# A change to a kernel

A Trainium2 kernel in Tile. Each change is traced through the code before it is run; then its result is given, and at the end why.

## The inputs

From the reference program:

~~~python
D_MODEL = 1024
BATCH = 1
SEQ = 512
DEPTH = 1
D_MIX = D_MODEL
MLA_HEADS = 4
QK_NOPE_DIM = 128
QK_ROPE_DIM = 64
QK_HEAD_DIM = QK_NOPE_DIM + QK_ROPE_DIM
V_HEAD_DIM = 128
Q_LORA_RANK = 256
KV_LORA_RANK = 128
ROPE_THETA = 10000.0
ATTN_Q_BLOCK = 128
MLA_WIDTH = MLA_HEADS * V_HEAD_DIM
SG_HEADS = 4
SG_HEAD_DIM = 128
SG_WIDTH = SG_HEADS * SG_HEAD_DIM
SG_CHUNK = 128
IN_COLS = Q_LORA_RANK + KV_LORA_RANK + QK_ROPE_DIM + 2 * SG_WIDTH
PEER_HEADS = 8
PEER_N_KEYS = 128
PEER_N_EXPERTS = PEER_N_KEYS * PEER_N_KEYS
PEER_TOPK = 16
PEER_QUERY_DIM = 256
PEER_HALF_DIM = PEER_QUERY_DIM // 2
PEER_TOKEN_BLOCK = 128
N_MOD = 6
EPS = 1e-6
kernel_name = "hymba_mla_gmlp_peer_adaln_encoder"
_drawn_inputs = setup_inputs
def setup_inputs(seed: int = 0) -> dict:
    key = jax.random.key(seed)
    ks = jax.random.split(key, 26)
    nrm = lambda k, shape, s: jax.random.normal(k, shape, jnp.float32) * s
    gain = lambda k, shape: 1.0 + 0.02 * jax.random.normal(k, shape, jnp.float32)
    L = DEPTH
    positions = (jnp.arange(SEQ, dtype=jnp.int32)[None, :]
                 + jax.random.randint(ks[2], (BATCH, 1), 0, 1024, dtype=jnp.int32))
    return {
        "x": nrm(ks[0], (BATCH, SEQ, D_MODEL), 1.0),
        "c": nrm(ks[1], (BATCH, D_MODEL), 1.0),
        "positions": positions,
        "w_ada": nrm(ks[3], (L, D_MODEL, N_MOD * D_MODEL), 0.5 * D_MODEL ** -0.5),
        "b_ada": nrm(ks[4], (L, N_MOD * D_MODEL), 0.02),
        "g_norm1": gain(ks[5], (L, D_MODEL)),
        "w_in": nrm(ks[6], (L, D_MODEL, IN_COLS), D_MODEL ** -0.5),
        "g_q_a": gain(ks[7], (L, Q_LORA_RANK)),
        "w_uq": nrm(ks[8], (L, Q_LORA_RANK, MLA_HEADS * QK_HEAD_DIM), Q_LORA_RANK ** -0.5),
        "g_kv_a": gain(ks[9], (L, KV_LORA_RANK)),
        "w_ukv": nrm(ks[10], (L, KV_LORA_RANK, MLA_HEADS * (QK_NOPE_DIM + V_HEAD_DIM)), KV_LORA_RANK ** -0.5),
        "g_sg": gain(ks[11], (L, SG_WIDTH)),
        "w_sg": nrm(ks[12], (L, SG_HEADS, SG_CHUNK, SG_CHUNK), SG_CHUNK ** -0.5),
        "b_sg": 1.0 + nrm(ks[13], (L, SG_HEADS, SG_CHUNK), 0.1),
        "g_attn_out": gain(ks[14], (L, MLA_WIDTH)),
        "g_sg_out": gain(ks[15], (L, SG_WIDTH)),
        "w_o": nrm(ks[16], (L, D_MIX, D_MODEL), D_MIX ** -0.5),
        "g_norm2": gain(ks[17], (L, D_MODEL)),
        "w_peer_q": nrm(ks[18], (L, D_MODEL, PEER_HEADS * PEER_QUERY_DIM), D_MODEL ** -0.5),
        "peer_keys": nrm(ks[19], (L, PEER_HEADS, 2, PEER_N_KEYS, PEER_HALF_DIM), PEER_HALF_DIM ** -0.5),
        "peer_u": nrm(ks[20], (L, PEER_N_EXPERTS, D_MODEL), D_MODEL ** -0.5),
        "peer_v": nrm(ks[21], (L, PEER_N_EXPERTS, D_MODEL), PEER_HEADS ** -0.5),
        "g_final": gain(ks[22], (D_MODEL,)),
    }
def setup_inputs(seed=0):
    import zlib
    import numpy as np
    out = dict(_drawn_inputs(seed))
    spreads = {}
    factors = {'g_norm1': 7.572,
     'g_q_a': 8.0,
     'g_kv_a': 8.0,
     'g_sg': 142.685,
     'b_sg': 29.864,
     'g_attn_out': 21.407,
     'g_sg_out': 51.919,
     'g_norm2': 26.112,
     'g_final': 23.003}
    for name, (base, spread) in spreads.items():
        noise = np.random.default_rng([zlib.crc32(name.encode()), seed]).standard_normal(out[name].shape)
        drawn = base * np.exp(spread * noise) if base else spread * noise
        out[name] = __import__('jax').numpy.asarray(drawn.astype(out[name].dtype))
    for name, factor in factors.items():
        out[name] = (out[name] * factor).astype(out[name].dtype)
    return out
~~~

## The kernel

This version passes the check below.

~~~python
from contextlib import ExitStack
import numpy as np
import concourse.bass as bass
import concourse.tile as tile
from concourse import mybir
from concourse._compat import with_exitstack
F32 = mybir.dt.float32
F32R = mybir.dt.float32r
BF16 = mybir.dt.bfloat16
I32 = mybir.dt.int32
U32 = mybir.dt.uint32
AF = mybir.ActivationFunctionType
ALU = mybir.AluOpType
AX = mybir.AxisListType
PSUM = bass.MemoryType.PSUM
P = 128
D = 1024
T = 512
NB = 4
KD = 8
H = 4
PH = 8
K = 16
NS = PH * K
ND = 3
TD = ND * P
GB = 3
NE = 128
AHEAD = 30
AHEAD_Q = 14
GE = 4
TC = 32
NTC = TD // TC
STAIR = ((0, 1, 16, 0), (1, 3, 8, 16), (4, 4, 4, 40), (8, 8, 1, 56))
NC = 64
SCALE = 192.0 ** -0.5
EPS = 1e-6
NEG = -3.0e38
TWO_PI = 6.283185307179586
MAGIC = 12582912.0
C1 = 6.28125
C2 = float(np.float32(TWO_PI - 6.28125))
C3 = float(np.float32(TWO_PI - 6.28125 - float(np.float32(TWO_PI - 6.28125))))
HALF_PI = 1.5707963267948966
PI_LO = 3.1415925
@with_exitstack
def tile_kernel(ctx: ExitStack, tc: tile.TileContext, a: dict, out: bass.AP):
    nc = tc.nc
    ctx.enter_context(nc.allow_low_precision("float32 products as sums of exact float32r parts"))
    def pool(st, name, side=None, space=None):
        kw = {} if space is None else {"space": space}
        return st.enter_context(tc.tile_pool(name=name, bufs=1, side=side, reuse_waits="tile", **kw))
    cp = pool(ctx, "const")
    def const(name, shape, src=None, q=None):
        t = cp.tile(shape, F32, name=name)
        if src is not None:
            (q or nc.gpsimd).dma_start(t, src)
        return t
    def split_into(hi, lo, src, eng=None):
        nc.scalar.copy(hi, src)
        (eng or nc.vector).tensor_sub(lo, src, hi.bitcast(F32))
    def mm3(o, l, r, first, last):
        (lh, ll), (rh, rl) = l, r
        nc.tensor.matmul(o, lhsT=lh, rhs=rh, start=first, stop=False)
        nc.tensor.matmul(o, lhsT=lh, rhs=rl, start=False, stop=False)
        nc.tensor.matmul(o, lhsT=ll, rhs=rh, start=False, stop=last)
    ct = const("ct", [P, KD], a["cT"], nc.sync)
    ident = const("ident_s", [P, P], a["ident"])
    iota = const("iota_s", [P, P], a["iota"])
    bada = const("bada_s", [P, 48], a["b_adaT"])
    g1c = const("g1c", [P, KD], a["g1T"])
    g2c = const("g2c", [P, KD], a["g2T"])
    cqg = const("cqg", [P, 3], a["glatT"])
    bsg = const("bsg_s", [P, H], a["bsgT"])
    freq = const("freq_s", [P, 2], a["freq"])
    ones = const("ones", [P, P])
    nc.gpsimd.memset(ones, 1.0)
    nhalf = const("nhalf", [P, 8])
    nc.gpsimd.memset(nhalf, -0.5)
    halfpi = const("halfpi", [P, 1])
    nc.gpsimd.memset(halfpi, HALF_PI)
    csil = const("csil", [P, KD])
    nc.scalar.activation(csil, ct, AF.Silu)
    gate2 = const("gate2", [P, D])
    x2d = tc.dram_tile([T, D], F32, name="x2d")
    gd = tc.dram_tile([NE // GE, P, NTC, GE, TC], F32, name="gd")
    def rstd_of(ss, n, tag):
        w = ss.shape[-1]
        ms = cp.tile([P, w], F32, name=f"{tag}_ms", tag="rs_ms", bufs=2)
        nc.vector.tensor_scalar(ms, ss, 1.0 / n, EPS, op0=ALU.mult, op1=ALU.add)
        r = cp.tile([P, w], F32, name=f"{tag}_r", tag="rs_r", bufs=6)
        nc.gpsimd.tensor_tensor(r, ms, nhalf[:, :w], op=ALU.pow)
        return r
    right = ExitStack()
    with ExitStack() as fr:
        ps = pool(fr, "ps", space=PSUM)
        B = pool(fr, "B")
        def acc_ps(name):
            return ps.tile([P, 512], F32, name=name, tag="acc", bufs=4)
        def tr_ps(name):
            return ps.tile([P, 512], F32, name=name, tag="tr", bufs=2)
        xs = []
        for b in range(NB):
            t = B.tile([P, D], F32, name=f"x{b}", tag=f"y{b}")
            nc.scalar.dma_start(t, a["x"][b * P:(b + 1) * P, :])
            xs.append(t)
        def mod_group(g):
            acc = B.tile([P, D], F32, name=f"macc{g}", tag="macc")
            for c in range(KD):
                if g < 2:
                    w = M0.tile([P, D], F32, name=f"wada{g}_{c}", tag="wada0", bufs=10)
                    q = nc.sync
                else:
                    w = B.tile([P, D], F32, name=f"wada{g}_{c}", tag="wada", bufs=3)
                    q = nc.gpsimd
                q.dma_start(w, a["w_ada"][c * P:(c + 1) * P, g * D:(g + 1) * D])
                if c == 0:
                    nc.vector.tensor_scalar_mul(acc, w, csil[:, 0:1])
                else:
                    nc.vector.scalar_tensor_tensor(acc, w, csil[:, c:c + 1], acc,
                                                   op0=ALU.mult, op1=ALU.add)
            return acc
        def mod_cols(g):
            acc = mod_group(g)
            p = ps.tile([P, 512], F32, name=f"mcol{g}", tag="mod", bufs=1)
            for j in range(KD):
                nc.tensor.matmul(p[:, j:j + 1], lhsT=acc[:, j * P:(j + 1) * P],
                                 rhs=ones[:, 0:1], start=True, stop=True)
            m = cp.tile([P, KD], F32, name=f"mcolb{g}")
            nc.vector.tensor_add(m, p[:, :KD], bada[:, g * KD:(g + 1) * KD])
            return m
        def mod_scale(g, gcol):
            m = mod_cols(g)
            nc.vector.scalar_tensor_tensor(m, m, 1.0, gcol, op0=ALU.add, op1=ALU.mult)
            return m
        def mod_row(g, row):
            nc.gpsimd.dma_start(row, a["b_ada"][:, g * D:(g + 1) * D].partition_broadcast(P))
            acc = mod_group(g)
            for hf in range(2):
                p = ps.tile([P, 512], F32, name=f"mrow{g}_{hf}", tag="mod", bufs=1)
                sl = slice(hf * 512, (hf + 1) * 512)
                nc.tensor.matmul(p, lhsT=ones, rhs=acc[:, sl], start=True, stop=True)
                nc.vector.tensor_add(row[:, sl], row[:, sl], p)
        def sumsq(src, dst, name):
            w = src.shape[-1]
            sq = B.tile([P, D], BF16, name=name, tag="sq", bufs=1)
            nc.scalar.activation(sq[:, :w], src, AF.Square, accum_out=dst)
        def affine(j, t, p, scol, shcol):
            if j % 2:
                nc.scalar.activation(t, p, AF.Identity, scale=scol[:, j:j + 1], bias=shcol[:, j:j + 1])
            else:
                nc.vector.tensor_scalar(t, p, scol[:, j:j + 1], shcol[:, j:j + 1], op0=ALU.mult, op1=ALU.add)
        def normed_T(src, scol, shcol, dhi, dlo, tag, post=None):
            ss = cp.tile([P, NB], F32, name=f"ss_{tag}")
            for b in range(NB):
                sumsq(src[b], ss[:, b:b + 1], f"sq_{tag}{b}")
            r = rstd_of(ss, D, tag)
            for b in range(NB):
                nc.vector.tensor_scalar_mul(src[b], src[b], r[:, b:b + 1])
            for j in range(KD):
                p = (tr_ps if j % 3 == 2 else acc_ps)(f"trx_{tag}{j}")
                for b in range(NB):
                    nc.tensor.transpose(p[:, b * P:(b + 1) * P], src[b][:, j * P:(j + 1) * P], ident)
                t = B.tile([P, T], F32, name=f"nt_{tag}{j}", tag="nt", bufs=2)
                affine(j, t, p, scol, shcol)
                split_into(dhi[:, j, :], dlo[:, j, :], t)
                if post is not None:
                    post(j, t)
        def load_w(name, src, c0, w):
            res = []
            for kh in range(2):
                raw = B.tile([P, 4, 512], F32, name=f"{name}{kh}r", tag="wr", bufs=2)
                nc.sync.dma_start(
                    raw[:, :, :w],
                    src[kh * 512:(kh + 1) * 512, c0:c0 + w].rearrange("(c p) n -> p c n", p=P))
                hi = B.tile([P, 4, 512], F32R, name=f"{name}{kh}h", tag="wh", bufs=2)
                lo = B.tile([P, 4, 512], F32R, name=f"{name}{kh}l", tag="wl", bufs=2)
                split_into(hi[:, :, :w], lo[:, :, :w], raw[:, :, :w])
                res.append((hi, lo))
            return res
        def proj(name, w, actT, evac):
            pss = [acc_ps(f"{name}{b}") for b in range(NB)]
            for kh in range(2):
                hi, lo = w[kh]
                for b in range(NB):
                    for c in range(4):
                        j = kh * 4 + c
                        bs = slice(b * P, (b + 1) * P)
                        mm3(pss[b], (actT[0][:, j, bs], actT[1][:, j, bs]), (hi[:, c, :], lo[:, c, :]),
                            j == 0, j == KD - 1)
            for b in range(NB):
                evac(b, pss[b])
        m0_st = ExitStack()
        M0 = pool(m0_st, "M0", side="right")
        s1 = mod_scale(1, g1c)
        sh1 = mod_cols(0)
        hT = [B.tile([P, KD, T], F32R, name=f"hT{i}", tag=f"hT{i}") for i in range(2)]
        normed_T(xs, s1, sh1, hT[0], hT[1], "n1")
        m0_st.close()
        qkv_st = ExitStack()
        Q = pool(qkv_st, "QKV", side="right")
        qnh, qnl = [Q.tile([P, H, T], F32R, name=f"qn{i}") for i in "hl"]
        knh, knl = [Q.tile([P, H, T], F32R, name=f"kn{i}") for i in "hl"]
        vv = Q.tile([P, NB, 512], F32, name="vv")
        kr = Q.tile([P, T], F32, name="kr")
        qr = [Q.tile([P, T], F32, name=f"qr{i}") for i in range(2)]
        with ExitStack() as s1st:
            S = pool(s1st, "S1")
            lat = S.tile([P, NB, 384], F32, name="lat")
            lss = S.tile([P, 2, NB], F32, name="lss")
            perm = S.tile([P, P], F32, name="perm_s")
            nc.gpsimd.dma_start(perm, a["perm"])
            wuq = S.tile([P, 2, 768], F32, name="wuq_s")
            wukv = S.tile([P, 1024], F32, name="wukv_s")
            posi = S.tile([P, T], I32, name="posi", tag="t0")
            nc.gpsimd.dma_start(posi, a["positions"].partition_broadcast(P))
            ang = S.tile([P, T], F32, name="ang", tag="t1")
            nc.vector.tensor_copy(ang, posi)
            nc.vector.tensor_scalar_mul(ang, ang, freq[:, 0:1])
            rn = S.tile([P, T], F32, name="rn", tag="t2")
            nc.vector.tensor_scalar(rn, ang, 1.0 / TWO_PI, MAGIC, op0=ALU.mult, op1=ALU.add)
            nc.vector.tensor_scalar_add(rn, rn, -MAGIC)
            for cst in (C1, C2, C3):
                nc.vector.scalar_tensor_tensor(ang, rn, -cst, ang, op0=ALU.mult, op1=ALU.add)
            nc.vector.tensor_scalar(ang, ang, PI_LO, -PI_LO, op0=ALU.min, op1=ALU.max)
            sin = S.tile([P, T], F32, name="sin")
            cos = S.tile([P, T], F32, name="cos")
            nc.scalar.activation(rn, ang, AF.Abs)
            nc.scalar.activation(sin, ang, AF.Sin, scale=freq[:, 1:2])
            nc.scalar.activation(cos, rn, AF.Sin, scale=-1.0, bias=halfpi[:, 0:1])
            def rope_from(p, o, name):
                raw = S.tile([P, T], F32, name=f"{name}_raw", tag="t1")
                nc.scalar.copy(raw, p)
                sw = tr_ps(f"{name}_sw")
                nc.tensor.matmul(sw, lhsT=perm, rhs=raw, start=True, stop=True)
                t = S.tile([P, T], F32, name=f"{name}_t", tag="t2")
                nc.vector.tensor_mul(t, sw, sin)
                nc.vector.tensor_mul(o, raw, cos)
                nc.vector.tensor_add(o, o, t)
            wl = load_w("wl", a["w_in"], 0, 512)
            nc.sync.dma_start(wuq, a["w_uq"].rearrange("(c p) n -> p c n", p=P))
            nc.sync.dma_start(wukv, a["w_ukv"])
            pss = [acc_ps(f"lat{b}") for b in range(NB)]
            pk = ps.tile([P, 512], F32, name="krp", tag="oacc", bufs=1)
            for kh in range(2):
                hi, lo = wl[kh]
                for b in range(NB):
                    for c in range(4):
                        j = kh * 4 + c
                        bs = slice(b * P, (b + 1) * P)
                        mm3(pss[b][:, :384], (hT[0][:, j, bs], hT[1][:, j, bs]),
                            (hi[:, c, :384], lo[:, c, :384]), j == 0, j == KD - 1)
                for c in range(4):
                    j = kh * 4 + c
                    mm3(pk, (hi[:, c, 384:], lo[:, c, 384:]), (hT[0][:, j, :], hT[1][:, j, :]),
                        j == 0, j == KD - 1)
            for b in range(NB):
                p = pss[b]
                sumsq(p[:, :256], lss[:, 0, b:b + 1], f"sql{b}")
                sumsq(p[:, 256:384], lss[:, 1, b:b + 1], f"sqk{b}")
                nc.vector.tensor_copy(lat[:, b, :], p[:, :384])
            rope_from(pk, kr, "kr")
            rq = rstd_of(lss[:, 0, :], 256, "rq")
            rkv = rstd_of(lss[:, 1, :], 128, "rkv")
            cT = S.tile([P, 3, T], F32, name="cT_s")
            for b in range(NB):
                nc.vector.tensor_scalar_mul(lat[:, b, :256], lat[:, b, :256], rq[:, b:b + 1])
                nc.vector.tensor_scalar_mul(lat[:, b, 256:], lat[:, b, 256:], rkv[:, b:b + 1])
            for j in range(3):
                p = tr_ps(f"trl{j}")
                for b in range(NB):
                    nc.tensor.transpose(p[:, b * P:(b + 1) * P], lat[:, b, j * P:(j + 1) * P], ident)
                nc.scalar.activation(cT[:, j, :], p, AF.Copy, scale=cqg[:, j:j + 1])
            for i in range(2):
                p = acc_ps(f"qr{i}")
                for c in range(2):
                    nc.tensor.matmul(p, lhsT=wuq[:, c, 512 + i * P:512 + (i + 1) * P], rhs=cT[:, c, :],
                                     start=c == 0, stop=c == 1)
                rope_from(p, qr[i], f"qr{i}")
            for h in range(H):
                p = acc_ps(f"qn{h}")
                for c in range(2):
                    nc.tensor.matmul(p, lhsT=wuq[:, c, h * P:(h + 1) * P], rhs=cT[:, c, :],
                                     start=c == 0, stop=c == 1)
                split_into(qnh[:, h, :], qnl[:, h, :], p)
                p = acc_ps(f"kn{h}")
                nc.tensor.matmul(p, lhsT=wukv[:, h * P:(h + 1) * P], rhs=cT[:, 2, :], start=True, stop=True)
                split_into(knh[:, h, :], knl[:, h, :], p)
            for b in range(NB):
                p = acc_ps(f"v{b}")
                nc.tensor.matmul(p, lhsT=cT[:, 2, b * P:(b + 1) * P], rhs=wukv[:, 512:], start=True, stop=True)
                nc.scalar.copy(vv[:, b, :], p)
        S = pool(fr, "S2")
        gsg = S.tile([P, 512], F32, name="gsg_s")
        nc.gpsimd.dma_start(gsg, a["g_sg"].partition_broadcast(P))
        wsg = S.tile([P, H, P], F32, name="wsg_s")
        nc.gpsimd.dma_start(wsg, a["w_sgT"])
        yss = cp.tile([P, 2, NB], F32, name="yss")
        vss = cp.tile([P, NB], F32, name="vss")
        yn = [B.tile([P, D], F32, name=f"yn{b}", tag=f"y{b}") for b in range(NB)]
        gate1 = S.tile([P, D], F32, name="gate1")
        go = S.tile([P, D], F32, name="go_s")
        nc.gpsimd.dma_start(go, a["g_out"].partition_broadcast(P))
        wv = load_w("wv", a["w_in"], 1024, 512)
        def evac_v(b, p):
            nc.scalar.activation(yn[b][:, :512], p, AF.Gelu)
            sumsq(yn[b][:, :512], vss[:, b:b + 1], f"sqv{b}")
        proj("vp", wv, hT, evac_v)
        mod_row(2, gate1)
        sh2 = mod_cols(3)
        s2 = mod_scale(4, g2c)
        mod_row(5, gate2)
        wu = load_w("wu", a["w_in"], 512, 512)
        proj("up", wu, hT, lambda b, p: nc.scalar.activation(yn[b][:, 512:], p, AF.Gelu))
        rv = rstd_of(vss, 512, "rv")
        vns = {}
        def vnorm(b):
            vns[b] = S.tile([P, 512], F32, name=f"vn{b}", tag="vn", bufs=2)
            nc.vector.scalar_tensor_tensor(vns[b], yn[b][:, :512], rv[:, b:b + 1], gsg,
                                           op0=ALU.mult, op1=ALU.mult)
        def mix(b):
            vn = vns.pop(b)
            p = acc_ps(f"mix{b}")
            for h in range(H):
                nc.tensor.matmul(p[:, h * P:(h + 1) * P], lhsT=wsg[:, h, :],
                                 rhs=vn[:, h * P:(h + 1) * P], start=True, stop=True)
            for h in range(H):
                o = yn[b][:, 512 + h * P:512 + (h + 1) * P]
                nc.vector.scalar_tensor_tensor(o, p[:, h * P:(h + 1) * P], bsg[:, h:h + 1], o,
                                               op0=ALU.add, op1=ALU.mult)
            sumsq(yn[b][:, 512:], yss[:, 1, b:b + 1], f"sqy{b}")
        def attend(b):
            bs = slice(b * P, (b + 1) * P)
            oacc = ps.tile([P, 512], F32, name=f"o{b}", tag="oacc", bufs=1)
            rs = S.tile([P, H], F32, name=f"rs{b}", tag="rs", bufs=2)
            for h in range(H):
                p = acc_ps(f"s{b}_{h}")
                mm3(p, (qnh[:, h, bs], qnl[:, h, bs]), (knh[:, h, :], knl[:, h, :]), True, False)
                r0 = (h % 2) * 64
                nc.tensor.matmul(p, lhsT=qr[h // 2][r0:r0 + 64, bs], rhs=kr[r0:r0 + 64, :],
                                 start=False, stop=True)
                mx = S.tile([P, 1], F32, name=f"mx{b}_{h}", tag="mx", bufs=4)
                nc.vector.reduce_max(mx, p, axis=AX.X)
                nc.vector.tensor_scalar_mul(mx, mx, -SCALE)
                pe = S.tile([P, T], F32, name=f"pe{b}_{h}", tag="pe", bufs=2)
                nc.scalar.activation(pe, p, AF.Exp, scale=SCALE, bias=mx, accum_out=rs[:, h:h + 1])
                pt = tr_ps(f"pt{b}_{h}")
                for c in range(NB):
                    nc.tensor.transpose(pt[:, c * P:(c + 1) * P], pe[:, c * P:(c + 1) * P], ident)
                pts = S.tile([P, T], F32, name=f"pts{b}_{h}", tag="pts", bufs=2)
                nc.vector.tensor_copy(pts, pt)
                for c in range(NB):
                    nc.tensor.matmul(oacc[:, h * P:(h + 1) * P], lhsT=pts[:, c * P:(c + 1) * P],
                                     rhs=vv[:, c, h * P:(h + 1) * P], start=c == 0, stop=c == NB - 1)
            nc.vector.reciprocal(rs, rs)
            for h in range(H):
                sl = slice(h * P, (h + 1) * P)
                nc.vector.tensor_scalar_mul(yn[b][:, sl], oacc[:, sl], rs[:, h:h + 1])
            sumsq(yn[b][:, :512], yss[:, 0, b:b + 1], f"sqa{b}")
        yT = [B.tile([P, KD, T], F32R, name=f"yT{i}", tag=f"hT{i}") for i in range(2)]
        def finish(b, g):
            sl = slice(g * 512, (g + 1) * 512)
            r = rstd_of(yss[:, g, b:b + 1], 512, f"ry{b}{g}")
            t = B.tile([P, T], F32, name=f"nt_y{b}{g}", tag="nt", bufs=2)
            nc.vector.scalar_tensor_tensor(t, yn[b][:, sl], r, go[:, sl], op0=ALU.mult, op1=ALU.mult)
            p = tr_ps(f"try{b}{g}")
            for j in range(4):
                nc.tensor.transpose(p[:, j * P:(j + 1) * P], t[:, j * P:(j + 1) * P], ident)
            js, bs = slice(g * 4, g * 4 + 4), slice(b * P, (b + 1) * P)
            split_into(yT[0][:, js, bs], yT[1][:, js, bs], p.rearrange("p (j t) -> p j t", t=P))
        vnorm(0)
        vnorm(1)
        attend(0)
        attend(1)
        for b in range(NB):
            mix(b)
            if b < 2:
                vnorm(b + 2)
            finish(b, 1)
            if b < 2:
                finish(b, 0)
        for b in (2, 3):
            attend(b)
            finish(b, 0)
        qkv_st.close()
        X = pool(right, "X2", side="right")
        x2 = [X.tile([P, D], F32, name=f"x2_{b}") for b in range(NB)]
        for b in range(NB):
            nc.scalar.dma_start(x2[b], a["x"][b * P:(b + 1) * P, :])
        for hf in range(2):
            sl = slice(hf * 512, (hf + 1) * 512)
            wo = load_w(f"wo{hf}", a["w_o"], hf * 512, 512)
            def evac_o(b, p):
                t = B.tile([P, T], F32, name=f"yg{hf}_{b}", tag="nt", bufs=2)
                nc.vector.tensor_mul(t, p, gate1[:, sl])
                nc.vector.tensor_add(x2[b][:, sl], x2[b][:, sl], t)
            proj(f"yo{hf}", wo, yT, evac_o)
        ss2 = cp.tile([P, NB], F32, name="ss2")
        for b in range(NB):
            nc.scalar.dma_start(x2d[b * P:(b + 1) * P, :], x2[b])
            sumsq(x2[b], ss2[:, b:b + 1], f"sq2{b}")
        r2 = [rstd_of(ss2[:, b:b + 1], D, f"n2{b}") for b in range(NB)]
    pp = pool(ctx, "persist")
    h2T = [pp.tile([P, KD, T], F32R, name=f"h2T{i}") for i in range(2)]
    h2g = pp.tile([P, D], F32, name="h2g")
    i1a = pp.tile([P, NB, PH, K], F32, name="i1a")
    i2a = pp.tile([P, NB, PH, K], F32, name="i2a")
    sca = pp.tile([P, NB, PH, K], F32, name="sca")
    gts = pp.tile([P, NB, PH, K], F32, name="gts")
    idx = pp.tile([P, NS], I32, name="idx")
    actg = pp.tile([P, NS], F32, name="actg")
    wg = pp.tile([P, NS], F32, name="wg")
    psa = pool(ctx, "psa", space=PSUM)
    up = pool(ctx, "upool")
    ar = pool(ctx, "aring")
    a_tiles = {}
    def a_load(e):
        raw = up.tile([P, KD, P], F32, name=f"u{e}r", tag="ur", bufs=3)
        nc.sync.dma_start(raw, a["u_t"][e])
        hi = up.tile([P, KD, P], F32R, name=f"u{e}h", tag="uh", bufs=2)
        lo = up.tile([P, KD, P], F32R, name=f"u{e}l", tag="ul", bufs=2)
        split_into(hi, lo, raw, nc.gpsimd if e < AHEAD else None)
        return hi, lo
    def a_mm(e, p, hl, c):
        mm3(p[:, :TD], (hl[0][:, c, :], hl[1][:, c, :]), (h2T[0][:, c, :TD], h2T[1][:, c, :TD]),
            c == 0, c == KD - 1)
    def a_psum(e):
        return psa.tile([P, 512], F32, name=f"pa{e}", tag="pa", bufs=2)
    def a_gelu(e, p):
        t = ar.tile([P, TD], F32, name=f"a{e}", tag="a", bufs=AHEAD + 1)
        nc.scalar.activation(t, p[:, :TD], AF.Gelu)
        a_tiles[e] = t
    def dense_a(e):
        hl = a_load(e)
        p = a_psum(e)
        for c in range(KD):
            a_mm(e, p, hl, c)
        a_gelu(e, p)
    with ExitStack() as qs:
        psq = pool(qs, "psq", space=PSUM)
        W = pool(qs, "wqp")
        def q_ps(name):
            return psq.tile([P, 512], F32, name=name, tag="q", bufs=6)
        pg = None
        for b in range(NB):
            nc.vector.tensor_scalar_mul(x2[b], x2[b], r2[b])
        pgs = [q_ps(f"h2gp{i}") for i in range(2)]
        for j in range(KD):
            p = q_ps(f"trx2{j}")
            for b in range(NB):
                nc.tensor.transpose(p[:, b * P:(b + 1) * P], x2[b][:, j * P:(j + 1) * P], ident)
            t = W.tile([P, T], F32, name=f"nt2_{j}", tag="qT", bufs=3)
            affine(j, t, p, s2, sh2)
            split_into(h2T[0][:, j, :], h2T[1][:, j, :], t)
            nc.tensor.transpose(pgs[j // 4][:, (j % 4) * P:(j % 4 + 1) * P], t[:, GB * P:(GB + 1) * P], ident)
        for i in range(2):
            nc.scalar.copy(h2g[:, i * 512:(i + 1) * 512], pgs[i])
        right.close()
        R = pool(qs, "route")
        keys = R.tile([P, 2 * PH, P], F32, name="keys_s")
        nc.gpsimd.dma_start(keys, a["keysT"])
        iota_b = R.tile([P, K], BF16, name="iota_b")
        nc.vector.tensor_copy(iota_b, iota[:, :K])
        wq = {}
        def load_wq(i):
            raw = W.tile([P, KD, P], F32, name=f"wq{i}r", tag="wqr", bufs=3)
            nc.sync.dma_start(raw, a["w_peer_q"][i])
            hi = W.tile([P, KD, P], F32R, name=f"wq{i}h", tag="wqh", bufs=2)
            lo = W.tile([P, KD, P], F32R, name=f"wq{i}l", tag="wql", bufs=2)
            split_into(hi, lo, raw, nc.gpsimd)
            wq[i] = (hi, lo)
        load_wq(0)
        load_wq(1)
        scores = {}
        def score(h):
            s_sb = R.tile([P, NB, 2, P], F32, name=f"s{h}", tag="s_sb", bufs=3)
            for f in range(2):
                i = 2 * h + f
                p = q_ps(f"q{i}")
                hi, lo = wq.pop(i)
                for j in range(KD):
                    mm3(p, (hi[:, j, :], lo[:, j, :]), (h2T[0][:, j, :], h2T[1][:, j, :]),
                        j == 0, j == KD - 1)
                if i + 2 < 2 * PH:
                    load_wq(i + 2)
                qT = W.tile([P, T], F32, name=f"qT{i}", tag="qT", bufs=3)
                nc.scalar.copy(qT, p)
                p = q_ps(f"sc{i}")
                for b in range(NB):
                    nc.tensor.matmul(p[:, b * P:(b + 1) * P], lhsT=qT[:, b * P:(b + 1) * P],
                                     rhs=keys[:, i, :], start=True, stop=True)
                nc.scalar.copy(s_sb[:, :, f, :], p.rearrange("p (b n) -> p b n", n=P))
            scores[h] = s_sb
        ahead = 0
        score(0)
        for h in range(PH):
            if h + 1 < PH:
                score(h + 1)
            while ahead < (h + 1) * AHEAD_Q // PH:
                dense_a(ahead)
                ahead += 1
            s_sb = scores.pop(h)
            v12 = R.tile([P, NB, 2, K], F32, name=f"v12_{h}", tag="v12", bufs=2)
            i12 = R.tile([P, NB, 2, K], U32, name=f"i12_{h}", tag="i12", bufs=2)
            for b in range(NB):
                for f in range(2):
                    sv = s_sb[:, b, f, :]
                    v = v12[:, b, f, :]
                    ix = i12[:, b, f, :]
                    tmp = R.tile([P, P], F32, name=f"tmp{h}{b}{f}", tag="tmp", bufs=2)
                    nc.vector.max(v[:, 0:8], sv)
                    nc.vector.max_index(ix[:, 0:8], v[:, 0:8], sv)
                    nc.vector.match_replace(tmp, v[:, 0:8], sv, NEG)
                    nc.vector.max(v[:, 8:16], tmp)
                    nc.vector.max_index(ix[:, 8:16], v[:, 8:16], tmp)
            cand = R.tile([P, NB, NC], F32, name=f"cd{h}", tag="cand", bufs=2)
            for r0, nr, ncol, p0 in STAIR:
                sh = [P, NB, nr, ncol]
                nc.vector.tensor_tensor(
                    cand[:, :, p0:p0 + nr * ncol].rearrange("p b (i j) -> p b i j", j=ncol),
                    v12[:, :, 0, r0:r0 + nr].unsqueeze(3).to_broadcast(sh),
                    v12[:, :, 1, :ncol].unsqueeze(2).to_broadcast(sh), op=ALU.add)
            ci = R.tile([P, NB, K], U32, name=f"ci{h}", tag="ci", bufs=2)
            for b in range(NB):
                cf = cand[:, b]
                cand2 = R.tile([P, NC], F32, name=f"ce{h}{b}", tag="cand2", bufs=2)
                sc = sca[:, b, h, :]
                nc.vector.max(sc[:, 0:8], cf)
                nc.vector.max_index(ci[:, b, 0:8], sc[:, 0:8], cf)
                nc.vector.match_replace(cand2, sc[:, 0:8], cf, NEG)
                nc.vector.max(sc[:, 8:16], cand2)
                nc.vector.max_index(ci[:, b, 8:16], sc[:, 8:16], cand2)
            rt_ = lambda n, dt=F32: R.tile([P, NB, K], dt, name=f"{n}{h}", tag=n, bufs=2)
            t3, t2 = rt_("t3", U32), rt_("t2", U32)
            nc.vector.tensor_single_scalar(t3, ci, 3, op=ALU.logical_shift_right)
            nc.vector.tensor_single_scalar(t2, ci, 2, op=ALU.logical_shift_right)
            row, st = rt_("row"), rt_("rst")
            rcf = R.tile([P, 2, NB, K], BF16, name=f"rcf{h}", tag="rcf", bufs=2)
            nc.vector.scalar_tensor_tensor(row, t3, 5.0, t2, op0=ALU.add, op1=ALU.max)
            nc.vector.scalar_tensor_tensor(row, row, 42.0, ci, op0=ALU.add, op1=ALU.max)
            nc.vector.tensor_scalar(row, row, -48.0, 0.0, op0=ALU.add, op1=ALU.max)
            nc.vector.tensor_copy(rcf[:, 0], row)
            nc.vector.tensor_scalar(st, row, 7.0, 8.0, op0=ALU.mult, op1=ALU.add)
            nc.vector.scalar_tensor_tensor(st, row, 15.0, st, op0=ALU.mult, op1=ALU.min)
            u = rt_("ru")
            nc.vector.tensor_scalar(u, row, 3.0, 24.0, op0=ALU.mult, op1=ALU.add)
            nc.vector.scalar_tensor_tensor(st, u, 48.0, st, op0=ALU.min, op1=ALU.min)
            nc.vector.tensor_add(st, st, row)
            nc.vector.tensor_sub(rcf[:, 1], ci, st)
            i12f = R.tile([P, NB, 2, K], BF16, name=f"i12f{h}", tag="i12f", bufs=2)
            nc.vector.tensor_copy(i12f, i12)
            for f, dst in ((0, i1a), (1, i2a)):
                oh = R.tile([P, NB, K, K], BF16, name=f"oh{h}{f}", tag="oh", bufs=2)
                nc.vector.tensor_tensor(
                    oh.rearrange("p b i j -> p (b i) j"),
                    rcf[:, f].rearrange("p b k -> p (b k)").unsqueeze(2).to_broadcast([P, NB * K, K]),
                    iota_b.unsqueeze(1).to_broadcast([P, NB * K, K]), op=ALU.is_equal)
                nc.vector.tensor_tensor(
                    oh, oh, i12f[:, :, f, :].unsqueeze(2).to_broadcast([P, NB, K, K]), op=ALU.mult)
                nc.vector.tensor_reduce(dst[:, :, h, :], oh, axis=AX.X, op=ALU.add)
        gflat = sca.rearrange("p b h k -> p (b h) k")
        gout = gts.rearrange("p b h k -> p (b h) k")
        nc.vector.tensor_tensor(gout, gflat, gflat[:, :, 0:1].to_broadcast([P, NB * PH, K]), op=ALU.subtract)
        nc.scalar.activation(gout, gout, AF.Exp)
        gsum = R.tile([P, NB * PH], F32, name="gsum")
        nc.vector.reduce_sum(gsum, gout, axis=AX.X)
        nc.vector.reciprocal(gsum, gsum)
        nc.vector.tensor_tensor(gout, gout, gsum.unsqueeze(2).to_broadcast([P, NB * PH, K]), op=ALU.mult)
        flat = lambda t, b: t.rearrange("p b h k -> p b (h k)")[:, b, :]
        nc.vector.scalar_tensor_tensor(idx, flat(i1a, GB), 128.0, flat(i2a, GB), op0=ALU.mult, op1=ALU.add)
    gp = pool(ctx, "gpool")
    with ExitStack() as gs:
        psq = pool(gs, "psg", space=PSUM)
        G = pool(gs, "gbuild")
        tTs = []
        for b in range(ND):
            p = psq.tile([P, 512], F32, name=f"gt{b}", tag="q", bufs=4)
            for i, src in enumerate((i1a, i2a, gts)):
                nc.tensor.transpose(p[:, i * P:(i + 1) * P], flat(src, b), ident)
            tT = G.tile([P, 3, P], F32, name=f"gT{b}")
            nc.scalar.copy(tT, p[:, :384].rearrange("p (i t) -> p i t", t=P))
            tTs.append(tT)
        iob = iota.unsqueeze(1).to_broadcast([P, 4, P])
        NG = TD // 4
        GPS = TC // 4
        o1s, o2s, pgs, stages = {}, {}, {}, {}
        def tok(n):
            return tTs[n * 4 // P], n * 4 % P
        def g_eq(n):
            tT, t0 = tok(n)
            bc = lambda i: tT[:, i, t0:t0 + 4].unsqueeze(2).to_broadcast([P, 4, P])
            o2s[n] = G.tile([P, 4, P], F32, name=f"o2_{n}", tag="o2", bufs=5)
            o1s[n] = G.tile([P, 4, P], F32, name=f"o1_{n}", tag="o1", bufs=6)
            nc.vector.tensor_tensor(o1s[n], iob, bc(0), op=ALU.is_equal)
            if n % 8 in (0, 3, 6):
                nc.vector.tensor_tensor(o1s[n], o1s[n], bc(2), op=ALU.mult)
            nc.vector.tensor_tensor(o2s[n], iob, bc(1), op=ALU.is_equal)
        def g_gate(n):
            tT, t0 = tok(n)
            if n % 8 not in (0, 3, 6):
                for i in range(4):
                    nc.scalar.activation(o1s[n][:, i, :], o1s[n][:, i, :], AF.Copy,
                                         scale=tT[:, 2, t0 + i:t0 + i + 1])
        def g_mm(n):
            pgs[n] = psq.tile([P, 512], F32, name=f"gg{n}", tag="q", bufs=4)
            o1, o2 = o1s.pop(n), o2s.pop(n)
            for i in range(4):
                nc.tensor.matmul(pgs[n][:, i * P:(i + 1) * P], lhsT=o2[:, i, :], rhs=o1[:, i, :],
                                 start=True, stop=True)
        def g_evac(n):
            k, q4 = divmod(n, GPS)
            if q4 == 0:
                stages[k] = G.tile([P, NE, TC], F32, name=f"st{k}", tag="st", bufs=2)
            nc.scalar.copy(stages[k][:, :, q4 * 4:q4 * 4 + 4], pgs.pop(n).rearrange("p (t e) -> p e t", t=4))
            if q4 == GPS - 1:
                nc.sync.dma_start(gd[:, :, k, :, :].rearrange("g p e t -> p g e t"),
                                  stages.pop(k).rearrange("p (g e) t -> p g e t", e=GE))
        nu = AHEAD - ahead
        todo = [[] for _ in range(NG + 12)]
        for k in range(nu):
            e = ahead + k
            s0 = k * NG // nu
            st = {}
            todo[s0].append(lambda e=e, st=st: st.update(hl=a_load(e)))
            for c in range(KD):
                def part(e=e, st=st, c=c):
                    if c == 0:
                        st["p"] = a_psum(e)
                    a_mm(e, st["p"], st["hl"], c)
                todo[s0 + 4 + c * NG // nu // KD].append(part)
            todo[s0 + 5 + NG // nu].append(lambda e=e, st=st: a_gelu(e, st["p"]))
        ahead = AHEAD
        with tc.manual_schedule(engines={nc.tensor.engine, nc.scalar.engine, nc.vector.engine}):
            for i in range(NG + 12):
                if i < NG:
                    g_eq(i)
                if 0 <= i - 1 < NG:
                    g_gate(i - 1)
                if 0 <= i - 3 < NG:
                    g_mm(i - 3)
                for fn in todo[i]:
                    fn()
                if 0 <= i - 5 < NG:
                    g_evac(i - 5)
    pso = pool(ctx, "pso", space=PSUM)
    vp = pool(ctx, "vpool")
    outs = [pso.tile([P, 512], F32, name=f"out{i}") for i in range(2 * ND)]
    accg = gp.tile([P, D], F32, name="accg")
    def gather(src, s, name):
        g = gp.tile([P, D], F32, name=name, tag="g", bufs=4)
        nc.gpsimd.indirect_dma_start(out=g, out_offset=None, in_=src,
                                     in_offset=bass.IndirectOffsetOnAxis(ap=idx[:, s:s + 1], axis=0))
        return g
    def gather_step(n):
        if n < NS:
            g = gather(a["peer_u"], n, f"gu{n}")
            scr = gp.tile([P, D], BF16, name=f"scr{n}", tag="scr", bufs=1)
            nc.vector.scalar_tensor_tensor(scr, g, 1.0, h2g, op0=ALU.mult, op1=ALU.mult,
                                           accum_out=actg[:, n:n + 1])
            if n == NS - 1:
                nc.scalar.activation(wg, actg, AF.Gelu)
                nc.vector.tensor_mul(wg, wg, flat(gts, GB))
        else:
            s = n - NS
            g = gather(a["peer_v"], s, f"gv{s}")
            if s == 0:
                nc.vector.tensor_scalar_mul(accg, g, wg[:, 0:1])
            else:
                nc.vector.scalar_tensor_tensor(accg, g, wg[:, s:s + 1], accg, op0=ALU.mult, op1=ALU.add)
    gt = None
    done = spent = 0
    for e in range(NE):
        if e + AHEAD < NE:
            dense_a(e + AHEAD)
        if e % GE == 0:
            gt = vp.tile([P, NTC, GE, TC], F32, name=f"g{e}", tag="g", bufs=2)
            nc.sync.dma_start(gt, gd[e // GE])
        vraw = vp.tile([P, D], F32, name=f"v{e}r", tag="vr", bufs=2)
        nc.sync.dma_start(vraw, a["peer_v"][e * P:(e + 1) * P, :])
        vh = vp.tile([P, D], F32R, name=f"v{e}h", tag="vh", bufs=2)
        vl = vp.tile([P, D], F32R, name=f"v{e}l", tag="vl", bufs=2)
        nc.scalar.copy(vh, vraw)
        last = nc.vector.tensor_sub(vl, vraw, vh.bitcast(F32))
        w = a_tiles.pop(e)
        wv3 = w.rearrange("p (c t) -> p c t", t=TC)
        nc.vector.tensor_tensor(wv3, wv3, gt[:, :, e % GE, :], op=ALU.mult)
        wh = vp.tile([P, TD], F32R, name=f"w{e}h", tag="wh", bufs=2)
        wl = vp.tile([P, TD], F32R, name=f"w{e}l", tag="wl", bufs=2)
        split_into(wh, wl, w)
        for b in range(ND):
            bs = slice(b * P, (b + 1) * P)
            for hf in range(2):
                sl = slice(hf * 512, (hf + 1) * 512)
                mm3(outs[2 * b + hf], (wh[:, bs], wl[:, bs]), (vh[:, sl], vl[:, sl]), e == 0, e == NE - 1)
        spent += 2 if e + AHEAD < NE else 1
        want = min(2 * NS, 2 * NS * spent // (2 * NE - AHEAD - 4))
        with tc.issue_after(last.ins):
            while done < want:
                gather_step(done)
                done += 1
    gfin = gp.tile([P, D], F32, name="gfin", tag="g", bufs=4)
    nc.sync.dma_start(gfin, a["g_final"].partition_broadcast(P))
    for b in (GB, 0, 1, 2):
        xr = vp.tile([P, D], F32, name=f"xr{b}", tag="vr", bufs=2)
        nc.sync.dma_start(xr, x2d[b * P:(b + 1) * P, :])
        y = up.tile([P, D], F32, name=f"yf{b}", tag="ur", bufs=3)
        if b == GB:
            nc.vector.tensor_mul(y, accg, gate2)
        else:
            for hf in range(2):
                sl = slice(hf * 512, (hf + 1) * 512)
                nc.vector.tensor_mul(y[:, sl], outs[2 * b + hf], gate2[:, sl])
        nc.vector.tensor_add(y, y, xr)
        ss = gp.tile([P, 1], F32, name=f"ssf{b}", tag="ssf", bufs=2)
        nc.scalar.activation(xr, y, AF.Square, accum_out=ss)
        r = rstd_of(ss, D, f"fin{b}")
        nc.vector.scalar_tensor_tensor(y, y, r[:, 0:1], gfin, op0=ALU.mult, op1=ALU.mult)
        nc.sync.dma_start(out[b * P:(b + 1) * P, :], y)
def arrays_of(i):
    def cols(v, n):
        return np.asarray(v).reshape(n, P).T
    w_in = np.asarray(i["w_in"])[0]
    w_uq = np.asarray(i["w_uq"])[0].reshape(256, H, 192)
    w_ukv = np.asarray(i["w_ukv"])[0].reshape(128, H, 256)
    inv = (np.float32(1.0) / (np.float32(10000.0) ** (np.arange(0, 64, 2, dtype=np.float32) / np.float32(64)))).astype(np.float32)
    freq = np.empty((P, 2), np.float32)
    freq[:, 0] = np.tile(inv, 4)
    freq[:, 1] = np.tile(np.repeat(np.float32([-1, 1]), 32), 2)
    perm = np.zeros((P, P), np.float32)
    for m in range(P):
        perm[m ^ 32, m] = 1.0
    peer_u = np.asarray(i["peer_u"])[0]
    arr = {
        "x": np.asarray(i["x"])[0],
        "cT": cols(i["c"], KD),
        "positions": np.asarray(i["positions"]).reshape(1, T),
        "w_ada": np.asarray(i["w_ada"])[0],
        "b_ada": np.asarray(i["b_ada"]),
        "b_adaT": cols(i["b_ada"], 48),
        "g1T": cols(i["g_norm1"], KD),
        "w_in": np.concatenate([w_in[:, :448], w_in[:, 384:448], w_in[:, 448:]], axis=1),
        "glatT": np.concatenate([cols(i["g_q_a"], 2), cols(i["g_kv_a"], 1)], axis=1),
        "w_uq": np.concatenate([w_uq[:, :, :128].reshape(256, 512), w_uq[:, :, 128:].reshape(256, 256)], axis=1),
        "w_ukv": np.concatenate([w_ukv[:, :, :128].reshape(128, 512), w_ukv[:, :, 128:].reshape(128, 512)], axis=1),
        "g_sg": np.asarray(i["g_sg"]).reshape(1, 512),
        "w_sgT": np.asarray(i["w_sg"])[0].transpose(2, 0, 1),
        "bsgT": np.asarray(i["b_sg"])[0].T,
        "g_out": np.concatenate([np.asarray(i["g_attn_out"]), np.asarray(i["g_sg_out"])], axis=1),
        "w_o": np.asarray(i["w_o"])[0],
        "g2T": cols(i["g_norm2"], KD),
        "w_peer_q": np.asarray(i["w_peer_q"])[0].reshape(KD, P, 2 * PH, P).transpose(2, 1, 0, 3),
        "keysT": np.asarray(i["peer_keys"])[0].transpose(3, 0, 1, 2).reshape(P, 2 * PH, P),
        "peer_u": peer_u,
        "u_t": peer_u.reshape(NE, P, KD, P).transpose(0, 3, 2, 1),
        "peer_v": np.asarray(i["peer_v"])[0],
        "g_final": np.asarray(i["g_final"]).reshape(1, D),
        "ident": np.eye(P, dtype=np.float32),
        "iota": np.tile(np.arange(P, dtype=np.float32), (P, 1)),
        "perm": perm,
        "freq": freq,
    }
    return {n: np.ascontiguousarray(v) for n, v in arr.items()}
def kernel(**inputs):
    import concourse.bacc as bacc
    from concourse.bass_utils import run_bass_kernel_spmd
    nc = bacc.Bacc("TRN2", target_bir_lowering=False, num_devices=1)
    arrays = arrays_of(inputs)
    aps = {n: nc.dram_tensor(n, v.shape, mybir.dt.from_np(v.dtype), kind="ExternalInput").ap()
           for n, v in arrays.items()}
    out = nc.dram_tensor("out_0_dram", (T, D), F32, kind="ExternalOutput").ap()
    with tile.TileContext(nc) as tc:
        tile_kernel(tc, aps, out)
    r = run_bass_kernel_spmd(nc, [arrays], core_ids=[0])
    return np.asarray(r.results[0]["out_0_dram"]).reshape(1, T, D)
~~~

## The check

Each version is built for the chip and then run in the instruction-level simulator with its race detector on. The run must end, and the outputs must be finite and agree with the reference within bounds. A version can fail by a data race, a semaphore race, a deadlock, NaN or inf, wrong values, a read of memory that it has not written, or a refusal by the build. The simulator fills memory that was never written with NaN and refuses most reads of bytes that still belong to an earlier tile. Tile gives a tile its slot at its first write; tiles of one tag take their slots in the order in which the code first writes them, while other ready work may be reordered; a deadlock over slots is found when the kernel is built.

## Change 1, to the kernel above

~~~diff
--- before.py
+++ after.py
@@ -27,7 +27,7 @@
 GB = 3
 NE = 128
 AHEAD = 30
-AHEAD_Q = 14
+AHEAD_Q = 17
 GE = 4
 TC = 32
 NTC = TD // TC
@@ -88,7 +88,7 @@
         w = ss.shape[-1]
         ms = cp.tile([P, w], F32, name=f"{tag}_ms", tag="rs_ms", bufs=2)
         nc.vector.tensor_scalar(ms, ss, 1.0 / n, EPS, op0=ALU.mult, op1=ALU.add)
-        r = cp.tile([P, w], F32, name=f"{tag}_r", tag="rs_r", bufs=6)
+        r = cp.tile([P, w], F32, name=f"{tag}_r", tag="rs_r", bufs=10)
         nc.gpsimd.tensor_tensor(r, ms, nhalf[:, :w], op=ALU.pow)
         return r
     right = ExitStack()
@@ -99,48 +99,49 @@
             return ps.tile([P, 512], F32, name=name, tag="acc", bufs=4)
         def tr_ps(name):
             return ps.tile([P, 512], F32, name=name, tag="tr", bufs=2)
-        xs = []
-        for b in range(NB):
-            t = B.tile([P, D], F32, name=f"x{b}", tag=f"y{b}")
-            nc.scalar.dma_start(t, a["x"][b * P:(b + 1) * P, :])
-            xs.append(t)
-        def mod_group(g):
+        def mod_load(g, c):
+            if g < 2:
+                w = M0.tile([P, D], F32, name=f"wada{g}_{c}", tag="wada0", bufs=12)
+                q = nc.sync
+            else:
+                w = B.tile([P, D], F32, name=f"wada{g}_{c}", tag="wada", bufs=3)
+                q = nc.gpsimd
+            q.dma_start(w, a["w_ada"][c * P:(c + 1) * P, g * D:(g + 1) * D])
+            return w
+        def mod_group(g, ws=None):
             acc = B.tile([P, D], F32, name=f"macc{g}", tag="macc")
             for c in range(KD):
-                if g < 2:
-                    w = M0.tile([P, D], F32, name=f"wada{g}_{c}", tag="wada0", bufs=10)
-                    q = nc.sync
-                else:
-                    w = B.tile([P, D], F32, name=f"wada{g}_{c}", tag="wada", bufs=3)
-                    q = nc.gpsimd
-                q.dma_start(w, a["w_ada"][c * P:(c + 1) * P, g * D:(g + 1) * D])
+                w = ws[c] if ws else mod_load(g, c)
                 if c == 0:
                     nc.vector.tensor_scalar_mul(acc, w, csil[:, 0:1])
                 else:
                     nc.vector.scalar_tensor_tensor(acc, w, csil[:, c:c + 1], acc,
                                                    op0=ALU.mult, op1=ALU.add)
             return acc
-        def mod_cols(g):
-            acc = mod_group(g)
-            p = ps.tile([P, 512], F32, name=f"mcol{g}", tag="mod", bufs=1)
-            for j in range(KD):
-                nc.tensor.matmul(p[:, j:j + 1], lhsT=acc[:, j * P:(j + 1) * P],
-                                 rhs=ones[:, 0:1], start=True, stop=True)
+        def mod_cols(g, ws=None):
+            acc = mod_group(g, ws)
             m = cp.tile([P, KD], F32, name=f"mcolb{g}")
-            nc.vector.tensor_add(m, p[:, :KD], bada[:, g * KD:(g + 1) * KD])
+            for hf in range(2):
+                p = ps.tile([P, 512], F32, name=f"mcol{g}_{hf}", tag="mod", bufs=1)
+                for j in range(4):
+                    nc.tensor.transpose(p[:, j * P:(j + 1) * P],
+                                        acc[:, (hf * 4 + j) * P:(hf * 4 + j + 1) * P], ident)
+                nc.vector.reduce_sum(m[:, hf * 4:hf * 4 + 4], p.rearrange("p (j k) -> p j k", k=P), axis=AX.X)
+            nc.vector.tensor_add(m, m, bada[:, g * KD:(g + 1) * KD])
             return m
-        def mod_scale(g, gcol):
-            m = mod_cols(g)
+        def mod_scale(g, gcol, ws=None):
+            m = mod_cols(g, ws)
             nc.vector.scalar_tensor_tensor(m, m, 1.0, gcol, op0=ALU.add, op1=ALU.mult)
             return m
         def mod_row(g, row):
-            nc.gpsimd.dma_start(row, a["b_ada"][:, g * D:(g + 1) * D].partition_broadcast(P))
+            nc.gpsimd.dma_start(row[0:1, :], a["b_ada"][:, g * D:(g + 1) * D])
             acc = mod_group(g)
+            nc.vector.tensor_add(acc[0:1, :], acc[0:1, :], row[0:1, :])
             for hf in range(2):
                 p = ps.tile([P, 512], F32, name=f"mrow{g}_{hf}", tag="mod", bufs=1)
                 sl = slice(hf * 512, (hf + 1) * 512)
                 nc.tensor.matmul(p, lhsT=ones, rhs=acc[:, sl], start=True, stop=True)
-                nc.vector.tensor_add(row[:, sl], row[:, sl], p)
+                nc.scalar.copy(row[:, sl], p)
         def sumsq(src, dst, name):
             w = src.shape[-1]
             sq = B.tile([P, D], BF16, name=name, tag="sq", bufs=1)
@@ -192,8 +193,17 @@
                 evac(b, pss[b])
         m0_st = ExitStack()
         M0 = pool(m0_st, "M0", side="right")
-        s1 = mod_scale(1, g1c)
-        sh1 = mod_cols(0)
+        ws1 = [mod_load(1, c) for c in range(KD)]
+        xs = []
+        for b in range(NB):
+            t = B.tile([P, D], F32, name=f"x{b}", tag=f"y{b}")
+            nc.sync.dma_start(t, a["x"][b * P:(b + 1) * P, :])
+            xs.append(t)
+        ws0 = [mod_load(0, c) for c in range(KD)]
+        s1 = mod_scale(1, g1c, ws1)
+        sh1 = mod_cols(0, ws0)
+        mark = cp.tile([P, 1], F32, name="mark")
+        mark = nc.gpsimd.tensor_copy(mark, sh1[:, 0:1])
         hT = [B.tile([P, KD, T], F32R, name=f"hT{i}", tag=f"hT{i}") for i in range(2)]
         normed_T(xs, s1, sh1, hT[0], hT[1], "n1")
         m0_st.close()
@@ -306,17 +316,25 @@
             nc.scalar.activation(yn[b][:, :512], p, AF.Gelu)
             sumsq(yn[b][:, :512], vss[:, b:b + 1], f"sqv{b}")
         proj("vp", wv, hT, evac_v)
-        mod_row(2, gate1)
-        sh2 = mod_cols(3)
-        s2 = mod_scale(4, g2c)
-        mod_row(5, gate2)
+        with tc.issue_after(mark.ins):
+            mod_row(2, gate1)
+            sh2 = mod_cols(3)
+            s2 = mod_scale(4, g2c)
+            mod_row(5, gate2)
         wu = load_w("wu", a["w_in"], 512, 512)
-        proj("up", wu, hT, lambda b, p: nc.scalar.activation(yn[b][:, 512:], p, AF.Gelu))
-        rv = rstd_of(vss, 512, "rv")
+        def u_proj(b):
+            bs = slice(b * P, (b + 1) * P)
+            p = acc_ps(f"up{b}")
+            for j in range(KD):
+                hi, lo = wu[j // 4]
+                mm3(p, (hT[0][:, j, bs], hT[1][:, j, bs]), (hi[:, j % 4, :], lo[:, j % 4, :]),
+                    j == 0, j == KD - 1)
+            nc.scalar.activation(yn[b][:, 512:], p, AF.Gelu)
+        rv = [rstd_of(vss[:, b:b + 1], 512, f"rv{b}") for b in range(NB)]
         vns = {}
         def vnorm(b):
             vns[b] = S.tile([P, 512], F32, name=f"vn{b}", tag="vn", bufs=2)
-            nc.vector.scalar_tensor_tensor(vns[b], yn[b][:, :512], rv[:, b:b + 1], gsg,
+            nc.vector.scalar_tensor_tensor(vns[b], yn[b][:, :512], rv[b], gsg,
                                            op0=ALU.mult, op1=ALU.mult)
         def mix(b):
             vn = vns.pop(b)
@@ -368,20 +386,19 @@
                 nc.tensor.transpose(p[:, j * P:(j + 1) * P], t[:, j * P:(j + 1) * P], ident)
             js, bs = slice(g * 4, g * 4 + 4), slice(b * P, (b + 1) * P)
             split_into(yT[0][:, js, bs], yT[1][:, js, bs], p.rearrange("p (j t) -> p j t", t=P))
-        vnorm(0)
-        vnorm(1)
-        attend(0)
-        attend(1)
         for b in range(NB):
+            vnorm(b)
+            attend(b)
+            if b < 2:
+                u_proj(2 * b)
+                u_proj(2 * b + 1)
             mix(b)
-            if b < 2:
-                vnorm(b + 2)
-            finish(b, 1)
-            if b < 2:
+            if b == 1:
+                finish(0, 1)
+                finish(0, 0)
+            if b:
+                finish(b, 1)
                 finish(b, 0)
-        for b in (2, 3):
-            attend(b)
-            finish(b, 0)
         qkv_st.close()
         X = pool(right, "X2", side="right")
         x2 = [X.tile([P, D], F32, name=f"x2_{b}") for b in range(NB)]
~~~

### Trace

1. The hunks, in order.
- `AHEAD_Q` 14 to 17: more `dense_a` calls in the routing loop; `nu` and the `todo` indices change.
- Tag `rs_r` 6 to 10 slots.
- `mod_load` split out, tag `wada0` 10 to 12 slots; `mod_cols` sums by transpose into the `mod` bank plus `reduce_sum`; `mod_row` loads the bias into partition 0 only and evacuates with `nc.scalar.copy`.
- Loads `ws1`, `xs`, `ws0` all on `nc.sync`, ahead of their readers; new GpSimd copy `mark`.
- Groups 2 to 5 under `issue_after(mark.ins)`; `u_proj(b)` replaces `proj("up")`; `rv` becomes four `[P,1]` tiles.
- New order of `vnorm`, `attend`, `u_proj`, `mix`, `finish`; tags `hT0/hT1`, `vn`, `acc`, `tr`, `oacc`, `nt`.

2. Do the `todo` indices stay in range? After h = 7, `ahead` = 8*17//8 = 17, so `nu` = 13. `NG` = 96 and `todo` has 108 entries. For k = 12, `s0` = 1152//13 = 88. The parts sit at 92 + (c*96//13)//8; c = 7 gives 672//13 = 51, 51//8 = 6, index 98. The gelu sits at 88 + 5 + 7 = 100, below 108 and after the last part. Consecutive `s0` values are 0, 7, 14, 22. Expert k holds `pa` from s0+4 to s0+12 and expert k+2 starts at s0+18 or later, so 2 slots suffice. For `uh`/`ul` (2 slots), load k+2 comes at s0+14 or later and the last read of k is at s0+10. Tag `a` has 31 slots for 30 experts ahead. All three rings turn.

3. Do sixteen `wada0` loads into twelve slots deadlock? `ws1` takes slots 1 to 8 and `ws0[0..3]` slots 9 to 12. `ws0[4..7]` wait for the release of `ws1[0..3]`. Those are read by `mod_group(1, ws1)` on VectorE, which needs `csil` (from `ct`, loaded first on `nc.sync`) and the first write of `macc1`, whose slot is free. Nothing there sits behind `ws0[4]` on the sync queue. The readers of `ws1` also precede those of `ws0` in code: `s1 = mod_scale(1, g1c, ws1)`, then `sh1 = mod_cols(0, ws0)`. The wait resolves.

4. Space while M0 is open, per partition. M0 is 12 × 4 = 48 KiB. B counted whole: `y0..3` 16, `macc` 4, `wada` 12, `sq` 2, `nt` 4, `wr/wh/wl` 48, `hT` 32, total 118. `const` holds `gate2` 4, three `[P,P]` tiles 1.5, and small tiles. The sum is about 175 KiB. The Trainium skill (SBUF — State Buffer) gives about 208 KiB usable, a margin far over 5 KiB. Four more `rs_r` slots and `mark` are tiny. No PSUM tag is added.

5. New `mod_cols`. The old value was m[p, j] = Σ_k acc[k, j*128+p]. The transpose of block hf*4+j gives p[q, j*128+k] = acc[k, (hf*4+j)*128+q]. `reduce_sum` over k of the view `p (j k) -> p j k` gives a `[P,4]` result into `m[:, hf*4:hf*4+4]`: the same sum. Both halves are written before `tensor_add(m, m, bada[...])`. The four fp32 transposes fill all 512 columns, with nothing accumulating. The Trainium skill (PSUM — Partial Sum Buffer) says a first-flag write clears bits, not data, so the earlier blocks survive. The reduce has one PSUM input, on VectorE, with fp32 output. The single `mod` slot makes hf = 1 wait for the reduce of hf = 0.

6. New `mod_row`. The DMA writes `row[0:1, :]`, shape `[1,1024]`, from `b_ada[:, g*D:(g+1)*D]`, also `[1,1024]`. The add reads only `row[0:1, :]`, so no unwritten partition is read, and both inputs start at partition 0. `matmul(p, lhsT=ones, rhs=acc[:, sl])` sums over partitions, so every output row gets the bias once. `nc.scalar.copy(row[:, sl], p)` then writes all 128 partitions of both halves. It depends on the matmul, which depends on the add that read `row`.

7. Can `mark` close a cycle? `tensor_copy(mark, sh1[:, 0:1])` is SBUF to SBUF, legal on GpSimd; `sh1` is complete by step 5. The edges bind only GpSimd instructions in the block: the `wada` and `row` DMAs of groups 2 to 5, all later in code. `sh1` needs `ws0`, `csil` (from `ct`, see step 3), `ident` and `bada`. The last two are issued at the top, outside the block, so `mark` waits on none of the bound DMAs. Its GpSimd neighbour is the `pow` in `rstd_of` for `n1`, whose input needs `xs` and `sumsq`, not `mark`.

8. Are the `hT` slots free when `yT` is first written? Each tag has one slot. The code order is: b = 0 `u_proj(0)`, `u_proj(1)`; b = 1 `u_proj(2)`, `u_proj(3)`, `mix(1)`, then `finish(0, 1)`. That call holds the first write of `yT`, and `u_proj(3)` is the last reader of `hT`. `if b == 1` delays it just far enough, and no `u_proj` needs anything from `finish`.

9. Order within each `yn[b]`.
- `[:, :512]` is written by `evac_v`, read by `vnorm(b)`, then overwritten by `attend(b)`; `vnorm(b)` stands first in the loop body.
- `[:, 512:]` is written by `u_proj(b)` before `mix(b)`: blocks 0 and 1 at b = 0, blocks 2 and 3 at b = 1.
- `yss[:, 0, b]` and `yss[:, 1, b]` come from `attend(b)` and `mix(b)`, both before `finish(b, ·)`.
- The finishes are (0,1), (0,0), (1,1), (1,0), then two each for b = 2 and b = 3. These eight cover j 0 to 7 of all four token blocks.

`u_proj` indexes `wu[j // 4]`, chunk `j % 4`, matching `j = kh*4 + c`, with start at j = 0 and stop at j = 7.

10. Slot pressure in the loop. `wu` holds both `wh` and both `wl` slots until `u_proj(3)`. It got them after `proj("vp")`, and `wo0` asks later in code. `vn` has one live tile per trip out of 2. Each `acc` tile is evacuated before the next is needed. For `rs_r`, `rv0..3` are live together and `rv3` is held until `vnorm(3)`. Six `ry` tiles are written before that, so at most 4 + 6 = 10 tiles are asked for, which fits ten slots even in strict rotation. After that come `ry31`, `ry30` and `r2[0..3]`, when every `rv` has been read. `rv[b]` is a `[P,1]` fp32 tile, written by the `pow` before `vnorm(b)` reads it.

11. Removed blocks. The kernel has no hand-written semaphore, so no wait leaves with the old `xs` loads or with `proj("up")`. The `y{b}` slots still pass from `xs` to `yn` after the transposes in `normed_T`.

12. Weighing. No unwritten read, wrong index or slot cycle was found. The riskiest new access is the first write of `yT` into the `hT` slots, closed by `if b == 1: finish(0, 1)` standing after `u_proj(3)`. Next are the sixteen loads into twelve `wada0` slots, closed by the order `s1` before `sh1`. The remaining risk is a slot deadlock at build from the longer life of `wu` and `hT`. The version should pass.

Verdict before the run: it passes the check (chance of passing: 85 in 100).

### Result

The version passed the check.

## Why change 1 passed

A near version deadlocked:

~~~text
DeadlockException: Deadlock detected!
Tile wo00h_1550 (needed by I-1552, InstTensorCopy from kernel.py::60) is waiting for a slot of tag 'wh' of pool 'B' (bufs=2); all of that tag's slots are held by wu0h_876, wu1h_882.
Tile wo10r_1672 (needed by I-1673, InstDMACopy from kernel.py::174) is waiting for a slot of tag 'wr' of pool 'B' (bufs=2); all of that tag's slots are held by wo00r_1548, wo01r_1554.
Tile yT0_902 (needed by I-1047, InstTensorCopy from kernel.py::60) is waiting for a slot of tag 'hT0' of pool 'B' (bufs=1); all of that tag's slots are held by hT0_187.
[cut]
~~~

From that version to this one:

~~~diff
--- before.py
+++ after.py
@@ -390,8 +390,14 @@
             vnorm(b)
             attend(b)
-            u_proj(b)
+            if b < 2:
+                u_proj(2 * b)
+                u_proj(2 * b + 1)
             mix(b)
-            finish(b, 1)
-            finish(b, 0)
+            if b == 1:
+                finish(0, 1)
+                finish(0, 0)
+            if b:
+                finish(b, 1)
+                finish(b, 0)
         qkv_st.close()
         X = pool(right, "X2", side="right")
~~~

The weak place is `yT`, allocated with `tag=f"hT{i}"` and one slot per tag. The rule comes from the code and the message (`bufs=1`): `yT` gets its slot only after the last reader of `hT`. The change moves those reads into `u_proj`. `if b < 2:` issues all four `u_proj` calls by b = 1, and `if b == 1: finish(0, 1)` puts the first write of `yT` after `u_proj(3)`. In the kernel before the change, `proj("up", ...)` stood ahead of every `finish`.

The near version called `finish(0, 1)` before `u_proj(1)`. Its message shows `yT0_902` waiting for the slot held by `hT0_187`. The message is cut, so the rest of the cycle is likely, not shown. Both `tr` slots stay with the two block 0 finishes, so `attend(1)` cannot transpose and both `pe` slots stay full. Score tiles `s1_2`, `s1_3`, `s2_0` and `s2_1` then hold the four `acc` slots. `up2` follows `s2_2` in that tag's write order and never starts, so `hT` is never released.

The other two lines follow from this. `wu0h_876` and `wu1h_882` await the unrun `u_proj` calls, which blocks `wo00h_1550` and then `wo10r_1672`. That deadlock gives no program. The passing version on a chip: not run.

The trace in hindsight. The forecast was right. Step 8 decided it: `u_proj(3)` is the last reader of `hT` and precedes `finish(0, 1)`. The counts hold on recount: `nu` = 13, indices 98 and 100 of 108, 118 KiB for B, and six `ry` tiles before `vnorm(3)`. Step 4 rested on an estimate for the small `const` tiles; the listed items add to 171.5 KiB. The result settles that space question and the slot deadlock left open in step 12, from the longer life of `wu` and `hT`.

To carry over. When a change moves reads of a tile later and another tile shares its one-slot tag, check that the last read of the old tile stands in the code before the first write of the new one. If it does not, follow the tiles that the blocked write holds to the tags that the late readers need.
